# A change to a kernel

A Trainium2 kernel in raw Bass. Each change is traced through the code before it is run; then its result is given, and at the end why.

## The inputs

From the reference program:

~~~python
D_MODEL = 2048
BATCH = 1
SEQ = 256
DEPTH = 1
GRID_W = 64
MIX_WIDTH = D_MODEL
CONV_WIDTH = MIX_WIDTH // 2
NA_HEADS = 16
NA_HEAD_DIM = (MIX_WIDTH - CONV_WIDTH) // NA_HEADS
NA_WIDTH = NA_HEADS * NA_HEAD_DIM
CONV_KERNEL = 31
WIN_ROWS_MAX = 8
WIN_COLS = 16
D_FF = 4 * D_MODEL
IN_COLS = 2 * CONV_WIDTH + 3 * NA_WIDTH
RMS_EPS = 1e-6
LN_EPS = 1e-5
NEG_INF = -1e30
H_A = 8
DQK_A = 128
DV_A = 256
D_A = H_A * DV_A
QK_A = H_A * DQK_A
CHUNK = 64
CONV_K = 4
H_B = 16
D_NOPE = 128
D_ROPE = 64
D_HQK = D_NOPE + D_ROPE
D_VB = 128
D_B = H_B * D_VB
Q_LORA = 512
KV_LORA = 512
Q_BLOCK = 128
ROPE_THETA = 10000.0
EPS = 1e-6
NEG_INF_2 = -1e30
SPLIT_SIZES = (QK_A, QK_A, D_A, D_A, H_A, H_A, D_A, Q_LORA, KV_LORA, D_ROPE, D_B, D_MODEL, D_MODEL)
N_IN = sum(SPLIT_SIZES)
_drawn_inputs = setup_inputs
def setup_inputs(seed=0):
    out = dict(first_inputs(seed))
    for name, value in second_inputs(seed + 1).items():
        if name != "x":
            out[name + "_2"] = value
    return out
def setup_inputs(seed=0):
    import zlib
    import numpy as np
    out = dict(_drawn_inputs(seed))
    spreads = {}
    factors = {'b_dw': 4.26,
     'conv_ln_b': 7.153,
     'rpb': 8.0,
     'norm_g_2': 8.0,
     'mlstm_norm_g_2': 8.0,
     'q_lat_g_2': 8.0,
     'kv_lat_g_2': 8.0,
     'q_norm_g_2': 8.0,
     'k_norm_g_2': 8.0}
    for name, (base, spread) in spreads.items():
        noise = np.random.default_rng([zlib.crc32(name.encode()), seed]).standard_normal(out[name].shape)
        drawn = base * np.exp(spread * noise) if base else spread * noise
        out[name] = __import__('jax').numpy.asarray(drawn.astype(out[name].dtype))
    for name, factor in factors.items():
        out[name] = (out[name] * factor).astype(out[name].dtype)
    return out
~~~

## The kernel

This version passes the check below. Parts that the changes do not touch are left out, as marked.

~~~python
from contextlib import ExitStack
from dataclasses import dataclass
import numpy as np
import concourse.bass as bass
from concourse import mybir
F32 = mybir.dt.float32
F32R = mybir.dt.float32r
I32 = mybir.dt.int32
ALU = mybir.AluOpType
ACT = mybir.ActivationFunctionType
AX = mybir.AxisListType
P = 128
NB = 512
# ... lines 14 to 26 left out
C_ID, C_MASK, C_MASKT, C_INVF = 0, 128, 512, 640
# ... lines 28 to 44 left out
    def add(*a, **k):
        out.append(Stripe(*a, **k))
# ... lines 47 to 112 left out
        s.first, s.last, s.pair = u, u + s.kts // s.per - 1, i % 2
# ... lines 114 to 117 left out
        self.part, self.slot = part, -2
# ... lines 119 to 121 left out
class Later:
    def __init__(self, earlier, base):
        later = isinstance(earlier, Later)
        self.sem, self.base = (earlier.sem, earlier.base + base) if later else (earlier, base)
class Waits:
    def __init__(self, engine):
        self.engine, self.past = engine, {}
    def wait_ge(self, sem, value):
        if isinstance(sem, Later):
            sem, value = sem.sem, sem.base + value
        if value > self.past.get(sem.name, 0):
            self.engine.wait_ge(sem, value)
            self.past[sem.name] = value
# ... lines 135 to 141 left out
def two_blocks(nc, d, out):
    with ExitStack() as ctx:
        def sb(name, shape, dt=F32):
            return ctx.enter_context(nc.sbuf_tensor(name, shape, dt))
        def sem(name):
            return ctx.enter_context(nc.semaphore(name))
# ... lines 148 to 150 left out
        ta_hi, ta_lo = sb("ta_hi", [P, 16, 256], F32R), sb("ta_lo", [P, 16, 256], F32R)
# ... lines 152 to 156 left out
        CST = sb("cst", [P, NCST])
# ... lines 158 to 161 left out
        sps = [ctx.enter_context(nc.psum_tensor(f"s{i}", [P, NB], F32)) for i in range(4)]
        def ar(a, n):
            return AR[:, a - 4096:a - 4096 + n]
        def vec(name, i=0, n=1, parts=P):
            a = VEC[name][0] + i
            return VC[0:parts, a:a + n]
# ... lines 168 to 175 left out
        ident = CST[:, C_ID:C_ID + P]
# ... lines 177 to 183 left out
        def E(name):
            return 2 * by[name].last + 1
# ... lines 186 to 201 left out
        XR = ar(4096, 4096).rearrange("p (t n) -> p t n", t=2)
# ... lines 203 to 230 left out
        RS = {}
# ... lines 232 to 239 left out
        na_mx, na_sm, na_rc = ([stat(2) for _ in range(4)] for _ in range(3))
        gqk = stat(1)
        uN, eN, kss = stat(16), stat(16), stat(2)
        ml_dn, ml_ss, ml_t1, ml_sc = ([stat(2) for _ in range(2)] for _ in range(4))
        lat_ss = [stat(2) for _ in range(2)]
        ssq, ssr, ssk = ([stat(16).rearrange("p (t h) -> p t h", t=2) for _ in range(2)] for _ in range(3))
        at_mx, at_nb, at_sm, at_rc = ([stat(2) for _ in range(3)] for _ in range(4))
# ... lines 247 to 253 left out
        d_gs = [sem(f"d_gs{i}") for i in range(4)]
        d_ly, d_lg = [sem(f"d_ly{i}") for i in range(2)], [sem(f"d_lg{i}") for i in range(2)]
        d_lx = [sem(f"d_lx{i}") for i in range(4)]
        d_out = sem("d_out")
# ... lines 258 to 264 stand in the diff
            "up_t", "sm_t", "row_t", "row_n", "ml_s", "ml_o", "ml_t")
        act_own, x_h, x_sq, gate_t, a_c, u_c, cv0, qk_e, qk_c = sems(
            "act_own", "x_h", "x_sq", "gate_t", "a_c", "u_c", "cv0", "qk_e", "qk_c")
        v_e, na_e, na_tc, na_x, ya_h, ln_c, ln_z, ln_th, yc_h = sems(
# ... lines 269 to 275 left out
        rs_in, r_half, dve_own, x_l, u_d, cv, upad, na_m, na_r = sems(
            "rs_in", "r_half", "dve_own", "x_l", "u_d", "cv", "upad", "na_m", "na_r")
        ya_l, ln_b, ln_n, ln_y, yc_l, mx_b, mx_a, x_a, up_s, up_l = sems(
            "ya_l", "ln_b", "ln_n", "ln_y", "yc_l", "mx_b", "mx_a", "x_a", "up_s", "up_l")
# ... lines 280 to 287 left out
        at_s = Later(na_s, 16)
        at_t = Later(na_t, 16)
        at_o = Later(na_o, 16)
        qk2_t = Later(qk_t, 8)
        uq_t = Later(qk2_t, 8)
        lat_t = Later(u_t, 4)
        qr_t = Later(ya_t, 4)
        kr_t = Later(ln_t, 4)
        uk_t = Later(ln2_t, 4)
        ao_t = Later(up_t, 32)
        yt_t = Later(x_t, 16)
        at_e = Later(na_e, 16)
# ... lines 300 to 313 stand in the diff
        va_e = Later(ln_z, 4)
        oa_t = Later(ln_th, 4)
        ga_t = Later(gate_t, 2)
        za_e = Later(a_c, 2)
        zb_e = Later(za_e, 4)
        gb_t = Later(ga_t, 4)
        yb_m = Later(mx_a, 6)
        yb_s = Later(ln_y, 4)
        dn_q = Later(mx_q, 8)
        out_a = Later(ln_b, 4)
        ORDER = ["r0", "ln", "mix0", "mix1", "x1", "dn0", "dn1", "x2", *(f"ml{h}" for h in range(8)), "lat0", "lat1", "q0", "k00", "k01",
                 "q1", "k10", "k11"]
        RSI = {n: i + 1 for i, n in enumerate(ORDER)}
        def ready(q, st, kt, t):
            n, p = st.name, kt // 2
            if st.T == "A":
                a = 0 if st.weight == "w_in" else X1 if st.weight == "w_up" else X2
# ... lines 331 to 340 stand in the diff
            elif n[0:3] == "mix":
                q.wait_ge(ya_h, p - 3)
                q.wait_ge(ya_l, p - 3)
            elif n[0:4] == "down":
                q.wait_ge(up_h, 4 * int(n[4]) + p % 4 + 1)
                q.wait_ge(up_l, 4 * int(n[4]) + p % 4 + 1)
            elif n[0:2] == "ya":
                q.wait_ge(ml_h, p + 1)
                q.wait_ge(ml_l, p + 1)
            elif n[0:2] == "yb":
# ... lines 351 to 381 left out
        B1, B2 = by["up00"].first, by["qk20"].first
# ... lines 383 to 388 left out
        def slots_and_splits():
            at = {}
            for v in range(NU):
                at.setdefault(2 * v - 9 if v < RING else done_slot(v - RING), []).append(v)
            return [(slot, at.get(slot, [])) for slot in range(-9, total_slots)]
        LN = E("v1") + 2
        NA0 = [E("v0") - 4 + 6 * i for i in range(8)] + [E("v1") + (-4, 0, 12, 16, 20, 24, 28, 32)[i] for i in range(8)]
        YA0 = [NA0[7] + 8, NA0[15] + 8]
        LNS = [LN, LN, LN + 1, LN + 1, LN + 4, LN + 4, LN + 6, LN + 6]
# ... lines 398 to 406 left out
        use = [(E(f"a{k // 2}") + 6 + k % 2, "u", k) for k in range(4)]
        use += [(E(("q0", "k0", "q1", "k1")[k // 2]) + 2 + k % 2, "qk", k) for k in range(8)]
        use += [(LNS[k], "ln", k) for k in range(8)]
# ... lines 410 to 413 left out
        use += [(E(f"uqn{k // 4}{k // 2 % 2}") + 2 + 2 * (k % 2), "uq", k) for k in range(8)]
        use += [(E(f"ukn{k // 4}{k // 2 % 2}") + 8 + 2 * (k % 2), "uk", k) for k in range(8)]
        use += [(E(f"ukn{k // 2}1") + 13 + k % 2, "kr", k) for k in range(4)]
        use += [(AO0[k // 2] + 2 * (k % 2), "ao", k) for k in range(8)]
# ... lines 418 to 424 stand in the diff
            empty = {b: [] for b in range(4)}
            def bank(b, *until):
                for s, v in empty[b]:
                    q.wait_ge(s, v)
                empty[b] = list(until)
                return sps[b]
            def turn(b, src, pair):
                for k in range(2):
                    for t in range(2):
                        c = (2 * pair + k) * P
                        ins = e.transpose(b[:, k * 256 + t * P:k * 256 + (t + 1) * P], src[:, t, c:c + P], ident)
                return ins
            def dense(u, j, tiles=(0, 1)):
                st = unit_of[u]
                kt = st.t0 + (u - st.first) * st.per + j
                c = st.cols
                first, last = u == st.first and j == 0, u == st.last and j == st.per - 1
# ... lines 442 to 446 left out
                for t in tiles:
                    ready(q, st, kt, t)
                hi, lo = (ta_hi, ta_lo) if st.T == "A" else (tb_hi, tb_lo)
# ... lines 450 to 509 left out
            def ya_side():
                for n in range(2):
                    for pair in range(2):
                        yield YA0[n] + 2 * pair
                        b = bank(TBK["ya", 2 * n + pair], (ya_h, 2 * n + pair + 1), (ya_l, 2 * n + pair + 1))
                        q.wait_ge(na_x, 8 * (n + 1))
                        turn(b, SG[2 + n], pair).then_inc(ya_t, 1)
            def ln_side():
                for g in range(4):
                    yield LNS[g]
                    t, hf = g // 2, g % 2
                    b = bank(TBK["ln", g], (ln_b, g + 1))
                    q.wait_ge(cv, 240)
                    for k in range(4):
                        ins = e.transpose(b[:, k * P:(k + 1) * P], CV[:, 4 * hf + k, t * P:(t + 1) * P], ident)
                    ins.then_inc(ln_t, 1)
                for pair in range(4):
                    yield LNS[4 + pair]
                    b = bank(TBK["ln", 4 + pair], (ln_z, pair + 1))
                    q.wait_ge(ln_n, 1)
                    turn(b, LNN, pair).then_inc(ln2_t, 1)
# ... lines 531 to 538 stand in the diff
                    ins.then_inc(x_t, 1)
            def up_side():
                for i in range(16):
                    for pair in range(2):
                        yield E(f"up{i // 2}{i % 2}") + 3 + pair
                        k = 2 * i + pair
                        b = bank(k % 4, (up_h, k + 1), (up_l, k + 1))
                        q.wait_ge(up_s, i + 1)
                        turn(b, SG[i % 4], pair).then_inc(up_t, 1)
            def qk2_side():
                for n in range(4):
                    for pair in range(2):
                        yield E(f"qk2{n}") + 2 + 4 * pair
                        b = bank(TBK["qk2", 2 * n + pair], (qk2_p, 2 * n + pair + 1))
                        q.wait_ge(qk2_e, n + 1)
                        turn(b, SG[(0, 2, 3, 0)[n]], pair).then_inc(qk2_t.sem, 1)
            def row_side():
                yield E("small") + 6
                b = bank(0, (sm_c, 1))
                q.wait_ge(sm_e, 1)
                for t in range(2):
                    ins = e.transpose(b[:, 80 * t:80 * t + 80], STG[1][0:80, t * P:(t + 1) * P], ident[0:80, 0:80])
                ins.then_inc(sm_t, 1)
                yield E("small") + 10
                b = bank(1, (row_i, 1))
                q.wait_ge(sm_c, 1)
                for g in range(2):
                    for t in range(2):
                        ins = e.matmul(b[0:8, g * 256 + t * P:g * 256 + (t + 1) * P], SM[:, t, 8 * g:8 * g + 8], ident,
# ... lines 568 to 678 left out
            def y_side():
                for n in range(4):
                    for pair in range(2):
# ... lines 682 to 685 left out
                        turn(b, SG[2 + n % 2], pair).then_inc(yt_t.sem, 1)
# ... lines 687 to 710 left out
        def act(e):
# ... lines 712 to 714 left out
            def square_sum(src, into, s, value):
                if junk_at[0] is not None:
                    q.wait_ge(*junk_at[0])
                e.activation(junk[:, 0:src.shape[1]], src, ACT.Square, accum_out=into).then_inc(s.sem if isinstance(s, Later) else s, 1)
                junk_at[0] = (s, value)
# ... lines 720 to 735 left out
            def split(u):
# ... lines 737 to 740 left out
                e.activation(whi[u % RING][:, 0:n], raw[u % RAW][:, 0:n], ACT.Copy).then_inc(s_hi, 1)
            def x_side():
                for p in range(8):
# ... lines 744 to 746 left out
                    for k in range(2):
                        ins = e.activation(ta_hi[:, 2 * p + k, :], XT[:, 2 * p + k, :], ACT.Copy,
                                           scale=vec("pre_mix_g", 2 * p + k))
                    ins.then_inc(x_h, 1)
# ... lines 751 to 764 left out
            def u_side():
                for n in range(2):
                    for pair in range(2):
# ... lines 768 to 770 left out
                        e.activation(UT[:, ct:ct + 2, 15:271], two(b), ACT.Copy).then_inc(u_c, 1)
# ... lines 772 to 775 left out
                    for ct in range(4 * n, 4 * n + 4):
                        e.activation(CV[:, ct, :], UT[:, ct, 0:256], ACT.Identity, scale=vec("w_dw", ct * 31),
                                     bias=vec("b_dw", ct)).then_inc(cv0, 1)
            def qk_side():
                for m, name in enumerate(("q0", "k0", "q1", "k1")):
                    yield E(name)
                    q.wait_ge(s_mm, mm_of(name))
                    q.wait_ge(rs_out, RSI["r0"])
# ... lines 784 to 787 left out
                    copy_scaled(by[name], SG[m % 2], RS["r0"][1]).then_inc(qk_e, 1)
                    for pair in range(2):
# ... lines 790 to 792 left out
                        q.wait_ge(x_sq, 8)
                        e.activation((KT1 if m % 2 else QT1)[:, ct:ct + 2, :], two(b), ACT.Copy,
                                     scale=1.0 if m % 2 else 0.125).then_inc(qk_c, 1)
            def v_side():
                for n in range(2):
                    yield E(f"v{n}")
                    q.wait_ge(s_mm, mm_of(f"v{n}"))
                    q.wait_ge(rs_out, RSI["r0"])
                    copy_scaled(by[f"v{n}"], V1[:, :, n * 512:(n + 1) * 512], RS["r0"][1]).then_inc(v_e, 1)
            def na_side():
                parts = [(NA0[i], "e", i) for i in range(16)] + [(NA0[i] + 4, "c", i) for i in range(16)]
                for slot, part, i in sorted(parts + [(NA0[i] + 6, "x", i) for i in range(16)]):
# ... lines 805 to 814 left out
                    elif part == "c":
# ... lines 816 to 818 left out
                        e.activation(na_tb[i % 2], sps[1][:, :], ACT.Copy).then_inc(na_tc, 1)
                    else:
# ... lines 821 to 824 left out
                        for h in range(2):
                            ins = e.activation(SG[2 + n][:, it, c0 + 64 * h:c0 + 64 * h + 64],
                                               sps[1][:, h * P + 64 * h:h * P + 64 * h + 64], ACT.Copy,
                                               scale=na_rc[k][:, h:h + 1])
# ... lines 829 to 836 left out
            def ln_side():
                for g in range(4):
# ... lines 839 to 842 left out
                    e.activation(LNN[:, t, hf * 512:(hf + 1) * 512], sps[b][:, :], ACT.Copy).then_inc(ln_c, 1)
                for two_at in (0, 2):
                    yield LNS[4 + two_at]
                    for pair in (two_at, two_at + 1):
# ... lines 847 to 852 left out
                        for k in range(2):
                            ct = 2 * pair + k
                            ins = e.activation(z[:, k * 256:(k + 1) * 256], sps[b][:, k * 256:(k + 1) * 256], ACT.Identity,
                                               scale=vec("ln_g", ct), bias=vec("ln_b", ct))
                        ins.then_inc(ln_z, 1)
                        q.wait_ge(ln_z, pair + 1)
                        e.activation(z[:, 512:1024], z[:, 0:512], ACT.Tanh, scale=0.5).then_inc(ln_th, 1)
                    for pair in (two_at, two_at + 1):
                        z = STG[pair % 2]
                        q.wait_ge(ln_y, pair + 1)
                        e.activation(tb_hi[:, 2 * pair:2 * pair + 2, :], z[:, 0:512].rearrange("p (k n) -> p k n", k=2),
                                     ACT.Copy, scale=0.5).then_inc(yc_h, 1)
            def mix_side():
                for n in range(4):
# ... lines 867 to 871 left out
                    elif n == 2:
# ... lines 873 to 876 left out
                for n in range(2):
                    yield E(f"mixq{n}")
                    q.wait_ge(mx_a, n + 1)
                    for t in range(2):
                        square_sum(FN[:, t, n * 512:(n + 1) * 512], mix_ss[:, 2 * n + t:2 * n + t + 1], mx_q, 2 * n + t + 1)
            def norm_side(b, base, last, added, squared, ss_of, gname, ss):
                def squares(t):
                    for m, n in enumerate(last):
                        k = len(last) * t + m
                        q.wait_ge(added[0], added[1] + k + 1)
                        square_sum(FN[:, t, n * 512:(n + 1) * 512], ss_of[:, 2 * n + t:2 * n + t + 1], squared[0],
# ... lines 888 to 908 stand in the diff
                return ins
            def up_side():
                for i in range(16):
                    st = by[f"up{i // 2}{i % 2}"]
                    yield E(st.name)
                    q.wait_ge(s_mm, st.last + 1)
                    q.wait_ge(rs_out, RSI["x1"])
                    if i < 2:
                        q.wait_ge(yc_l, 3 + i)
                    elif i == 2:
                        q.wait_ge(mx_b, 4)
                    elif i == 3:
# ... lines 921 to 923 left out
                    for t in range(2):
                        ins = e.activation(SG[i % 4][:, t], gps[st.pair][t][:, :], ACT.Relu, scale=RS["x1"][1][:, t:t + 1])
# ... lines 926 to 932 left out
            def down_side():
                for n in range(4):
                    yield E(f"down0{n}")
                    q.wait_ge(s_mm, mm_of(f"down0{n}"))
                    q.wait_ge(x_a, 8)
# ... lines 938 to 949 left out
            def qk2_side():
                for n in range(4):
                    st, b = by[f"qk2{n}"], (0, 2, 3, 0)[n]
                    yield E(st.name)
                    q.wait_ge(s_mm, st.last + 1)
                    q.wait_ge(rs_out, RSI["x2"])
                    q.wait_ge(*((up_t, 32), (up_t, 32), (up_t, 32), (qk2_t, 2))[n])
                    copy_scaled(st, SG[b], RS["x2"][1]).then_inc(qk2_e, 1)
                    for pair in range(2):
# ... lines 959 to 962 left out
                        q.wait_ge(x_a, 16)
                        if k >= 2:
                            q.wait_ge(qk2_r, k - 1)
                        e.activation(pre[:, :, 3:259], two(bk), ACT.Copy).then_inc(qk2_p, 1)
# ... lines 967 to 969 left out
                        e.activation(pre[:, :, 3:259], QK2[:, ct:ct + 2, :], ACT.Tanh, scale=0.5).then_inc(qk2_th, 1)
            def row_side():
# ... lines 972 to 974 left out
                e.activation(STG[1][0:80, 0:256], gps[by["small"].pair][0][0:80, 0:256], ACT.Copy).then_inc(sm_e, 1)
                yield E("small") + 6
                q.wait_ge(sm_t, 1)
                q.wait_ge(rs_out, RSI["x2"])
# ... lines 979 to 988 left out
                q.wait_ge(act_own, own.then(e.activation(ab, ab, ACT.Exp, scale=-1.0)))
# ... lines 990 to 992 left out
                e.activation(ROWS[7], ROWS[7], ACT.Exp, scale=-1.0).then_inc(row_x, 1)
            def va_side():
                for n in range(4):
                    st = by[f"va{n}"]
                    yield E(st.name)
                    q.wait_ge(s_mm, st.last + 1)
                    q.wait_ge(rs_out, RSI["x2"])
                    q.wait_ge(x_a, 16)
                    for t in range(2):
                        ins = e.activation(V2[:, t, 2 * n:2 * n + 2, 0:256],
                                           gps[st.pair][t][:, :].rearrange("p (h n) -> p h n", h=2), ACT.Copy,
                                           scale=RS["x2"][1][:, t:t + 1])
# ... lines 1005 to 1024 left out
            def ml_side():
                for n in range(4):
# ... lines 1027 to 1030 left out
                    for slot, part, h in sorted(parts):
# ... lines 1032 to 1045 left out
                        else:
                            k = 2 * n + h
                            q.wait_ge(ml_t, k + 1)
                            q.wait_ge(s_mm, mm_of("down73"))
# ... lines 1050 to 1059 left out
            def lat_side():
                for w, name in enumerate(("cq", "ckv")):
# ... lines 1062 to 1064 left out
                    copy_scaled(by[name], SG[w], RS["x2"][1]).then_inc(lat_e, 1)
# ... lines 1066 to 1095 left out
            def uqr_side():
                for hf in range(2):
# ... lines 1098 to 1105 left out
                    for pair in range(2):
# ... lines 1107 to 1113 left out
                        e.activation(HQR[:, 2 * pair:2 * pair + 2, :], two(b), ACT.Copy).then_inc(qr_c.sem, 1)
            def uqn_side():
                for i in range(4):
                    st = by[f"uqn{i // 2}{i % 2}"]
                    yield E(st.name)
                    q.wait_ge(s_mm, st.last + 1)
# ... lines 1120 to 1122 left out
                    for pair in range(2):
# ... lines 1124 to 1131 left out
                        e.activation(HQT[:, c:c + 2, :], two(b), ACT.Copy, scale=gqk).then_inc(uq_c.sem, 1)
            def ukn_side():
                for i in range(4):
# ... lines 1135 to 1137 left out
                    q.wait_ge(s_mm, st.last + 1)
# ... lines 1139 to 1141 left out
            def key_side():
                for i in range(4):
                    hf, n = i // 2, i % 2
                    st = by[f"ukn{hf}{n}"]
                    for pair in range(2):
# ... lines 1147 to 1151 left out
                        e.activation(HKT[:, c:c + 2, :], two(b), ACT.Copy).then_inc(uk_c, 1)
# ... lines 1153 to 1161 left out
            def uv_side():
                for i in range(4):
                    st = by[f"uv{i // 2}{i % 2}"]
                    yield E(st.name)
                    q.wait_ge(s_mm, st.last + 1)
# ... lines 1167 to 1172 left out
            def at_side():
                parts = [(AT0[i], "e", i) for i in range(16)] + [(AT0[i] + 4, "c", i) for i in range(16)]
                for slot, part, i in sorted(parts):
# ... lines 1176 to 1178 left out
                    if part == "e":
                        q.wait_ge(at_b, i + 1)
                        for t, (a, z) in enumerate(((0, 128), (128, 384))):
                            ins = e.activation(pb[:, a:z], pb[:, a:z], ACT.Exp, bias=at_nb[i % 3][:, t:t + 1],
                                               scale=sc[:, t, h:h + 1], accum_out=at_sm[i % 3][:, t:t + 1])
                        ins.then_inc(at_e.sem, 1)
                    else:
# ... lines 1186 to 1188 left out
                        e.activation(at_tb[i % 3], sps[1][:, 0:384], ACT.Copy).then_inc(at_c.sem, 1)
# ... lines 1190 to 1197 left out
            def y_side():
                for n in range(4):
                    for pair in range(2):
                        yield E(f"yb1{n}") + 3 + pair
                        k = 2 * n + pair
                        q.wait_ge(yt_t, k + 1)
                        q.wait_ge(s_mm, mm_of("gb3"))
                        turn_hi(ta_hi, 4 * n + 2 * pair, k % 4, 0.5).then_inc(yt_h.sem, 1)
            e.dma_start(CST[:, :], d["cst"]).then_inc(d_cst, 16)
            e.dma_start(VC[:, :], d["vec"]).then_inc(d_vec, 16)
# ... lines 1208 to 1222 left out
        def dve(e):
# ... lines 1224 to 1227 left out
            def low(u):
# ... lines 1229 to 1233 left out
                e.tensor_tensor(l, r, h.bitcast(F32), ALU.subtract).then_inc(s_lo, 1)
# ... lines 1235 to 1245 left out
            def mean_of(ss4, ss, name):
                q.wait_ge(dve_own, own.then(e.tensor_reduce(ss, ss4.rearrange("p (c t) -> p t c", t=2), AX.X, ALU.add)))
                e.tensor_scalar(RS[name][0], ss, 1.0 / 2048, 1e-6, ALU.mult, ALU.add).then_inc(rs_in, 1)
            def x_side():
                for p in range(8):
                    yield 2 * p - 9
                    q.wait_ge(x_h, p + 1)
                    for k in range(2):
                        kt = 2 * p + k
                        ins = e.scalar_tensor_tensor(ta_lo[:, kt, :], XT[:, kt, :], vec("pre_mix_g", kt),
                                                     ta_hi[:, kt, :].bitcast(F32), ALU.mult, ALU.subtract)
                    ins.then_inc(x_l, 1)
                yield 13
                q.wait_ge(x_sq, 8)
                mean_of(ss4_x, ss_x, "r0")
                yield E("gate0")
                q.wait_ge(x_l, 8)
                e.memset(UT[:, :, 0:15], 0.0)
                e.memset(UT[:, :, 271:286], 0.0).then_inc(upad, 1)
                q.wait_ge(rs_out, RSI["r0"])
                e.tensor_scalar(r0h, RS["r0"][1], 0.5, None, ALU.mult).then_inc(r_half, 1)
# ... lines 1267 to 1312 left out
            def ln_side():
                for g in range(4):
# ... lines 1315 to 1317 left out
                    e.bn_stats(ln6[t][:, 6 * hf:6 * hf + 6], sps[TBK["ln", g]][:, :]).then_inc(ln_b, 1)
# ... lines 1319 to 1323 left out
                    ins = e.tensor_scalar(RS["ln"][0][:, t:t + 1], lnmv[t][:, 1:2], 1e-5, None, ALU.add)
                ins.then_inc(rs_in, 1)
                q.wait_ge(rs_out, RSI["ln"])
                for t in range(2):
                    ins = e.tensor_scalar(LNN[:, t], LNN[:, t], lnmv[t][:, 0:1], RS["ln"][1][:, t:t + 1], ALU.subtract, ALU.mult)
                ins.then_inc(ln_n, 1)
                for two_at in (0, 2):
# ... lines 1331 to 1336 left out
                    for pair in (two_at, two_at + 1):
                        z = STG[pair % 2][:, 0:512].rearrange("p (k n) -> p k n", k=2)
                        q.wait_ge(yc_h, pair + 1)
                        e.scalar_tensor_tensor(tb_lo[:, 2 * pair:2 * pair + 2, :], z, 0.5,
                                               tb_hi[:, 2 * pair:2 * pair + 2, :].bitcast(F32), ALU.mult,
                                               ALU.subtract).then_inc(yc_l, 1)
            def gain(n, tiles=(0, 1)):
                for t in tiles:
                    f = FN[:, t, n * 512:(n + 1) * 512]
                    ins = e.tensor_tensor(f, f, PG[:, n * 512:(n + 1) * 512], ALU.mult)
                return own.then(ins)
            def add_psum(st, n, tiles=(0, 1)):
                for t in tiles:
                    f = FN[:, t, n * 512:(n + 1) * 512]
# ... lines 1351 to 1357 stand in the diff
                        k = len(last) * t + m
                        if t == 0:
                            q.wait_ge(half_mm, halves + m + 1)
                        else:
                            q.wait_ge(s_mm, st.last + 1)
                        if names[0] == "mixq":
                            q.wait_ge(mx_b, n + 1)
                        else:
                            q.wait_ge(dn_a, 24 + n)
                        add_psum(st, n, (t,)).then_inc(added[0], 1)
# ... lines 1368 to 1417 stand in the diff
                    st = by[f"mixc{n}"]
                    yield E(st.name)
                    q.wait_ge(s_mm, st.last + 1)
                    q.wait_ge(mx_c, n + 1)
# ... lines 1422 to 1425 left out
                gained = [0]
                for n in range(2):
                    st = by[f"mixq{n}"]
                    yield E(st.name)
                    q.wait_ge(s_mm, st.last + 1)
# ... lines 1431 to 1436 left out
                    gained[0] = gain(n)
                yield from norm_side(B1, X1, (2, 3), (mx_a, 2), (mx_q, 4), 0, ("mixq", "mix"), mix_ss, "pre_mlp_g",
                                     (x1_ss, ss_x1, "x1"), gained)
# ... lines 1440 to 1450 left out
            def down_side():
                gained = [0]
                for c in range(1, 8):
                    for n in range(4 if c < 7 else 3):
                        st = by[f"down{c}{n}"]
                        yield E(st.name)
                        q.wait_ge(s_mm, st.last + 1)
# ... lines 1458 to 1470 left out
                q.wait_ge(rs_out, RSI["x2"])
                e.tensor_scalar(r2h, RS["x2"][1], 0.5, None, ALU.mult).then_inc(r_half, 1)
# ... lines 1473 to 1506 left out
            def qk2_side():
                yield E("qk20") - 2
                q.wait_ge(x_a, 16)
# ... lines 1510 to 1512 left out
                for n in range(4):
                    for pair in range(2):
                        yield E(f"qk2{n}") + 2 + 4 * pair
                        p, ct = 2 * n + pair, 4 * n + 2 * pair
# ... lines 1517 to 1523 stand in the diff
                                w, src, o = vec("conv_w", (ct + k) * 4 + m), pre[:, k, m:m + 256], QK2[:, ct + k, :]
                                if m == 0:
                                    ins = e.tensor_scalar(o, src, w, None, ALU.mult)
                                else:
# ... lines 1528 to 1534 left out
            def row_side():
                li, fp, ab, lf, F, u, M, en, one = ROWS
                gb = vec("gb", 0, 2, 8)
                yield E("small") + 8
                q.wait_ge(x_a, 16)
                ones = own.then(e.memset(one, 1.0))
                kr, gk = SM[:, :, 16:80], vec("gkr", 0, 64)
# ... lines 1542 to 1554 left out
                e.tensor_scalar(fp, sps[1][0:8, 256:512], gb[:, 1:2], None, ALU.add).then_inc(row_i, 1)
# ... lines 1556 to 1558 left out
                q.wait_ge(dve_own, own.then(e.scalar_tensor_tensor(lf, fp, 0.0, ab, ALU.min, ALU.subtract)))
                q.wait_ge(dve_own, ones)
                q.wait_ge(dve_own, own.then(e.tensor_tensor_scan(F, one, lf, 0.0, ALU.mult, ALU.add)))
                q.wait_ge(dve_own, own.then(e.tensor_tensor(u, li, F, ALU.subtract)))
# ... lines 1563 to 1567 left out
                e.tensor_copy(eN, sps[0][:, 16:32]).then_inc(row_d, 1)
# ... lines 1569 to 1576 left out
            def ml_side():
                mk = CST[:, C_MASKT:C_MASKT + P].unsqueeze(1).to_broadcast([P, 2, P])
                for n in range(4):
# ... lines 1580 to 1583 left out
                    for slot, part, h in sorted(parts):
                        yield slot
                        i = h % 2
                        t1, sc, dn, ss = ml_t1[i], ml_sc[i], ml_dn[i], ml_ss[i]
                        if part == "a":
# ... lines 1589 to 1592 left out
                            e.tensor_tensor(E3[:, 0:3:2, :], mk, sps[1][:, 0:256].rearrange("p (c n) -> p c n", c=2),
                                            ALU.subtract).then_inc(ml_a, 1)
# ... lines 1595 to 1600 left out
                        elif part == "x":
# ... lines 1602 to 1612 left out
                            q.wait_ge(dve_own, own.then(e.tensor_tensor(t1, t1, ss, ALU.mult)))
# ... lines 1614 to 1626 left out
            def ya2_side():
                for n in range(4):
                    st, b = by[f"ya{n}"], SG[2 + n % 2]
                    yield E(st.name)
                    q.wait_ge(s_mm, st.last + 1)
# ... lines 1632 to 1660 left out
            squares = []
            def head_squares(b, heads, into, s, value):
                if squares:
                    q.wait_ge(*squares.pop())
# ... lines 1665 to 1710 left out
            def ukn_side():
                for i in range(4):
# ... lines 1713 to 1728 left out
                    if n == 1:
                        yield E(st.name) + 8
                        q.wait_ge(krope, 1)
                        q.wait_ge(*squares.pop())
# ... lines 1733 to 1739 left out
            def at_side():
                parts = [(AT0[i], "m", i) for i in range(16)] + [(AT0[i], "r", i) for i in range(16)]
                for slot, part, i in sorted(parts + [(AT0[i] + 6, "x", i) for i in range(16)]):
# ... lines 1743 to 1745 left out
                    if part == "m":
# ... lines 1747 to 1750 left out
                        e.tensor_tensor(pb, sps[0][:, 0:384], CST[:, C_MASK:C_MASK + 384], ALU.add).then_inc(at_m.sem, 1)
# ... lines 1752 to 1779 left out
            def y_side():
                for part in range(2):
                    for n in range(4):
# ... lines 1783 to 1785 left out
                        q.wait_ge(s_mm, st.last + 1)
# ... lines 1787 to 1793 left out
                        if part == 1:
                            for pair in range(2):
                                yield E(st.name) + 3 + pair
                                i = 2 * n + pair
                                q.wait_ge(yt_h, i + 1)
                                e.scalar_tensor_tensor(ta_lo[:, 2 * i:2 * i + 2, :], two(i % 4), 0.5,
                                                       ta_hi[:, 2 * i:2 * i + 2, :].bitcast(F32), ALU.mult,
                                                       ALU.subtract).then_inc(yt_l.sem, 1)
            def out_side():
                for n in range(4):
                    st, x = by[f"out{n}"], SG[OUT[n]]
                    for t in range(2):
                        if n < 3:
                            yield E(st.name)
                            q.wait_ge(s_mm, st.last + 1)
# ... lines 1809 to 1817 left out
            own.then(e.tensor_tensor(gqk, vec("gqn"), vec("gkn"), ALU.mult))
# ... lines 1819 to 1822 left out
            for slot, units in slots_and_splits():
                for g in sides:
                    g.upto(slot)
# ... lines 1826 to 1829 left out
        def pool(e):
            q = Waits(e)
            before = []
            def alone(ins, s, value):
                ins.then_inc(s, 1)
                before.append((s, value))
            def last_done():
# ... lines 1837 to 1844 stand in the diff
                    yield at[name]
                    v, r = RS[name]
                    q.wait_ge(rs_in, i + 1)
                    last_done()
                    alone(e.tensor_tensor(r, v, half[:, 0:v.shape[1]], ALU.pow), rs_out, i + 1)
            def km_side():
                for pr in range(8):
# ... lines 1852 to 1857 left out
                    for k, (p, c) in enumerate(((0, 0), (64, 256))):
# ... lines 1859 to 1866 left out
            def x_side():
# ... lines 1868 to 1870 left out
                for c in range(4):
                    e.dma_start(XR[:, :, c * 512:(c + 1) * 512], xd[:, :, c * 512:(c + 1) * 512]).then_inc(d_xr, 16)
# ... lines 1873 to 1882 left out
            for slot in range(total_slots):
                for g in sides:
                    g.upto(slot)
            for g in sides:
                g.upto(END)
        def sync(e):
# ... lines 1889 to 1900 left out
                return d[name][n].rearrange("p (t n) -> p t n", t=2)
            def gain_side():
                yield E("down10")
                q.wait_ge(x_a, 8)
# ... lines 1905 to 1912 stand in the diff
                    yield E(f"ya{n}")
                    q.wait_ge(ya_y, n + 1)
                    e.dma_start(kept("ys", n), SG[2 + n % 2]).then_inc(d_ys[n], 16)
                for n in range(4):
# ... lines 1917 to 1919 left out
            def y_side():
                for k in range(8):
# ... lines 1922 to 1933 left out
                    elif k in (4, 5):
                        q.wait_ge(d_ys[k - 2], 32)
                    elif k > 5:
                        q.wait_ge(yt_t, 2 * (k - 6) + 2)
# ... lines 1938 to 1974 left out
        def _(eng):
            sync(eng)
        @block.scalar
        def _(eng):
            act(eng)
        @block.vector
        def _(eng):
            dve(eng)
        @block.gpsimd
        def _(eng):
            pool(eng)
        @block.tensor
        def _(eng):
# ... lines 1988 to 2073 left out
~~~

## The check

Each version is built for the chip and then run in the instruction-level simulator with its race detector on. The run must end, and the outputs must be finite and agree with the reference within bounds. A version can fail by a data race, a semaphore race, a deadlock, NaN or inf, wrong values, a read of memory that it has not written, or a refusal by the build. The simulator fills memory that was never written with NaN and refuses most reads of bytes that still belong to an earlier tile.

## Change 1, to the kernel above

~~~diff
--- before.py
+++ after.py
@@ -258,7 +258,7 @@
         s_hi, s_lo, s_mm, half_mm = sem("w_hi"), sem("w_lo"), sem("mm_unit"), sem("half_mm")
         def sems(*names):
             return (sem(n) for n in names)
-        X1, X2 = 8, 16
+        X1, X2 = 8, 24
         x_t, u_t, qk_t, na_s, na_t, na_o, ya_t, ln_t, ln2_t = sems(
             "x_t", "u_t", "qk_t", "na_s", "na_t", "na_o", "ya_t", "ln_t", "ln2_t")
         up_t, sm_t, row_t, row_n, ml_s, ml_o, ml_t = sems(
@@ -300,14 +300,14 @@
         at_c = Later(na_tc, 16)
         uq_e = Later(qk_e, 4)
         uq_c = Later(qk_c, 8)
-        yt_h = Later(x_h, 24)
+        yt_h = Later(x_h, 40)
         lat_h = Later(ya_h, 4)
         qr_c = Later(u_c, 4)
         ao_h = Later(up_h, 32)
         uk_e = Later(ln_c, 4)
         at_m = Later(na_m, 16)
         at_r = Later(na_r, 16)
-        yt_l = Later(x_l, 24)
+        yt_l = Later(x_l, 40)
         lat_l = Later(ya_l, 4)
         ao_l = Later(up_l, 32)
         uv_e = Later(v_e, 2)
@@ -331,10 +331,12 @@
                 if st.weight == "w_out_2":
                     q.wait_ge(yt_h, p + 1)
                     q.wait_ge(yt_l, p + 1)
+                elif a:
+                    q.wait_ge(x_h, a + 2 * NORM_AT[t, p // 2] + p % 2 + 1)
+                    q.wait_ge(x_l, a + 2 * NORM_AT[t, p // 2] + p % 2 + 1)
                 else:
-                    i = 4 * t + p // 2 if a else p
-                    q.wait_ge(x_h, a + i + 1)
-                    q.wait_ge(x_l, a + i + 1)
+                    q.wait_ge(x_h, p + 1)
+                    q.wait_ge(x_l, p + 1)
             elif n[0:4] == "mixc":
                 q.wait_ge(yc_h, p + 1)
                 q.wait_ge(yc_l, p + 1)
@@ -418,7 +420,8 @@
         TBK = {(name, k): 2 + i % 2 for i, (_, name, k) in enumerate(sorted(use))}
         UK, GB = (2, 3, 2, 3), (0, 1, 0, 1)
         OUT = (4, 0, 1, 2)
-        NORM_TURNS = ((0, 0, -1), (0, 1, -1), (0, 2, -1), (0, 3, 0), (1, 0, 3), (1, 1, 3), (1, 2, 3), (1, 3, 4))
+        NORM_TURNS = ((0, 0, -2), (0, 1, -1), (1, 0, 2), (1, 1, 3), (0, 2, 4), (1, 2, 5), (0, 3, 8), (1, 3, 9))
+        NORM_AT = {(t, c): i for i, (t, c, _) in enumerate(NORM_TURNS)}
         GQK = 1
         def pe(e):
             q = Waits(e)
@@ -531,8 +534,8 @@
             def norm_side(b, base):
                 for t, c, slot in NORM_TURNS:
                     yield 2 * b + slot
-                    i, k = base - X1 + 4 * t + c, base + 4 * t + c
-                    s = bank(c, (x_h, k + 1), (x_l, k + 1))
+                    i = (0 if base == X1 else 8) + NORM_AT[t, c]
+                    s = bank(NORM_AT[t, c] % 4, (x_h, base + 2 * NORM_AT[t, c] + 2), (x_l, base + 2 * NORM_AT[t, c] + 2))
                     q.wait_ge(x_a, i + 1)
                     for m in range(4):
                         ins = e.transpose(s[:, m * P:(m + 1) * P], XR[:, t, (4 * c + m) * P:(4 * c + m + 1) * P], ident)
@@ -888,21 +891,23 @@
                                    squared[1] + k + 1)
                 yield 2 * b - 5
                 squares(0)
-                for t, c, slot in NORM_TURNS:
+                for i, (t, c, slot) in enumerate(NORM_TURNS):
                     yield 2 * b + slot
-                    q.wait_ge(x_t, base - X1 + 4 * t + c + 1)
+                    if i == 2:
+                        squares(1)
+                    q.wait_ge(x_t, (0 if base == X1 else 8) + i + 1)
                     q.wait_ge(s_mm, mm_of("v1") if base == X1 else mm_of("up71"))
                     for m in range(4):
                         kt = 4 * c + m
-                        ins = e.activation(ta_hi[:, kt, t * P:(t + 1) * P], sps[c][:, m * P:(m + 1) * P], ACT.Copy,
+                        ins = e.activation(ta_hi[:, kt, t * P:(t + 1) * P], sps[i % 4][:, m * P:(m + 1) * P], ACT.Copy,
                                            scale=vec(gname, kt))
-                    ins.then_inc(x_h, 1)
-                    if (t, c) == (0, 0):
-                        squares(1)
+                        if m % 2:
+                            ins.then_inc(x_h, 1)
                 for c in range(4):
-                    yield 2 * b + 6 + c
+                    yield 2 * b + 10 + c
                     for t in range(2):
-                        square_sum(XR[:, t, c * 512:(c + 1) * 512], ss[:, 2 * c + t:2 * c + t + 1], x_sq, base + 2 * c + t + 1)
+                        square_sum(XR[:, t, c * 512:(c + 1) * 512], ss[:, 2 * c + t:2 * c + t + 1], x_sq,
+                                   (8 if base == X1 else 16) + 2 * c + t + 1)
             def copy_scaled_one(st, dst):
                 for t in range(2):
                     ins = e.activation(dst[:, t], gps[st.pair][t][:, :], ACT.Copy)
@@ -1351,7 +1356,6 @@
                     ins = e.tensor_tensor(f, f, gps[st.pair][t][:, :], ALU.add)
                 return ins
             def norm_side(b, base, last, added, squared, halves, names, ss_of, gname, ss, gained):
-                a = base - X1
                 def finish(t):
                     for m, n in enumerate(last):
                         st = by[names[0] + str(n)]
@@ -1368,50 +1372,58 @@
                 def root(t):
                     q.wait_ge(squared[0], squared[1] + len(last) * (t + 1))
                     mean_of_tile(ss_of, t, names[1] + str(t))
-                    q.wait_ge(added[0], added[1] + len(last) * (t + 1))
-                    for n in last:
-                        gained[0] = gain(n, (t,))
                 def add(t, c):
                     xc, f = (v[:, t, c * 512:(c + 1) * 512] for v in (XR, FN))
+                    if c in last:
+                        q.wait_ge(added[0], added[1] + len(last) * (t + 1))
+                        gained[0] = gain(c, (t,))
                     q.wait_ge(rs_out, RSI[names[1] + str(t)])
                     q.wait_ge(dve_own, gained[0])
                     q.wait_ge(d_xr, 64)
                     e.scalar_tensor_tensor(xc, f, RS[names[1] + str(t)][1], xc, ALU.mult, ALU.add).then_inc(x_a, 1)
                 def low_of(t, c):
-                    q.wait_ge(x_h, base + 4 * t + c + 1)
+                    i = NORM_AT[t, c]
                     for m in range(4):
                         kt = 4 * c + m
-                        ins = e.scalar_tensor_tensor(ta_lo[:, kt, t * P:(t + 1) * P], sps[c][:, m * P:(m + 1) * P],
+                        q.wait_ge(x_h, base + 2 * i + m // 2 + 1)
+                        ins = e.scalar_tensor_tensor(ta_lo[:, kt, t * P:(t + 1) * P], sps[i % 4][:, m * P:(m + 1) * P],
                                                      vec(gname, kt), ta_hi[:, kt, t * P:(t + 1) * P].bitcast(F32), ALU.mult,
                                                      ALU.subtract)
-                    ins.then_inc(x_l, 1)
+                        if m % 2:
+                            ins.then_inc(x_l, 1)
                 yield 2 * b - 5
                 finish(0)
                 root(0)
+                yield 2 * b - 4
                 add(0, 0)
                 add(0, 1)
                 yield 2 * b - 3
-                add(0, 2)
-                add(0, 3)
+                low_of(0, 0)
                 yield 2 * b - 1
-                low_of(0, 0)
                 finish(1)
                 low_of(0, 1)
                 root(1)
+                yield 2 * b
+                add(1, 0)
+                add(1, 1)
+                yield 2 * b + 2
+                low_of(1, 0)
+                yield 2 * b + 3
+                low_of(1, 1)
+                yield 2 * b + 4
+                add(0, 2)
                 low_of(0, 2)
-                yield 2 * b
+                yield 2 * b + 5
+                add(1, 2)
+                low_of(1, 2)
+                yield 2 * b + 8
+                add(0, 3)
                 low_of(0, 3)
-                add(1, 0)
-                yield 2 * b + 1
-                for c in range(1, 4):
-                    add(1, c)
-                yield 2 * b + 3
-                for c in range(3):
-                    low_of(1, c)
-                yield 2 * b + 4
+                yield 2 * b + 9
+                add(1, 3)
                 low_of(1, 3)
-                yield 2 * b + 9
-                q.wait_ge(x_sq, base + 8)
+                yield 2 * b + 13
+                q.wait_ge(x_sq, 16 if base == X1 else 24)
                 mean_of(*ss)
             def mix_side():
                 for n in range(4):
@@ -1517,7 +1529,7 @@
                         pre = PRE[p % 2]
                         q.wait_ge(qk2_p, p + 1)
                         q.wait_ge(dve_own, zeroed)
-                        q.wait_ge(x_sq, X2 + 8)
+                        q.wait_ge(x_sq, 24)
                         q.wait_ge(d_x2s, 64)
                         for m in range(4):
                             for k in range(2):
@@ -1837,8 +1849,8 @@
                 if before:
                     q.wait_ge(*before.pop())
             def root_side():
-                at = {"r0": 13, "ln": LN + 2, "mix0": 2 * B1 - 5, "mix1": 2 * B1 - 1, "x1": 2 * B1 + 9,
-                      "dn0": 2 * B2 - 5, "dn1": 2 * B2 - 1, "x2": 2 * B2 + 9,
+                at = {"r0": 13, "ln": LN + 2, "mix0": 2 * B1 - 5, "mix1": 2 * B1 - 1, "x1": 2 * B1 + 13,
+                      "dn0": 2 * B2 - 5, "dn1": 2 * B2 - 1, "x2": 2 * B2 + 13,
                       "lat0": E("cq"), "lat1": E("ckv"), "q0": E("uqn01"), "k00": E("ukn00"), "k01": E("ukn01"),
                       "q1": E("uqn11"), "k10": E("ukn10"), "k11": E("ukn11"), **{f"ml{h}": ML0[h] + 4 for h in range(8)}}
                 for i, name in enumerate(ORDER):
@@ -1905,8 +1917,8 @@
                 e.dma_start(PG, d["post_mlp_g"]).then_inc(d_pg2, 16)
             def x2_side():
                 for c in range(4):
-                    yield E("down73") + 3 * c
-                    q.wait_ge(x_a, 8 + 4 + c + 1)
+                    yield E("down73") + 4 + 3 * c
+                    q.wait_ge(x_a, 8 + NORM_AT[1, c] + 1)
                     e.dma_start(kept("x2s", c), XR[:, :, c * 512:(c + 1) * 512]).then_inc(d_x2s, 16)
             def spill_side():
                 for n in range(4):
~~~

### Trace

1. The hunks, in order.
 - `X2` goes from 16 to 24; this shifts targets on `x_h` and `x_l`.
 - `yt_h` and `yt_l` bases go from 24 to 40.
 - `ready`: for normed operands, targets become `a + 2 * NORM_AT[t, p // 2] + p % 2 + 1`.
 - `NORM_TURNS` is reordered and respaced; `NORM_AT` is new.
 - PE `norm_side`: bank `NORM_AT[t, c] % 4`, released on `base + 2 * NORM_AT + 2`.
 - ACT `norm_side`: `squares(1)` moves to `i == 2`, reads come from `sps[i % 4]`, `x_h` rises after `m` = 1 and `m` = 3, and the `x_sq` squares move later.
 - DVE `norm_side`: gain moves into `add`, `low_of` waits per half, and the order is new.
 - DVE `qk2_side`: literal 24. Pool: roots `x1` and `x2` at +13. Sync: `x2_side` waits by `NORM_AT`.

2. Semaphore totals. On `x_h` the first `x_side` gives 8, the first norm 8 turns × 2 = 16 (total 24), the second 16 more (total 40). `X1, X2 = 8, 24` and base 40 agree. `x_l` has the same counts. `x_t` still rises once per turn, 8 per norm, so `Later(x_t, 16)` holds. `x_sq` rises 8 per phase: 8, 16, 24. The squares' junk value, `(8 if base == X1 else 16) + 2 * c + t + 1`, runs 9..16 and 17..24, matching the waits 16 and 24.

3. Does `x_a` follow the turn order? DVE adds run (0,0), (0,1), (1,0), (1,1), (0,2), (1,2), (0,3), (1,3). `NORM_AT` numbers them 0..7 in that order, and PE waits `x_a, i + 1`. In `x2_side`, c=0 waits 8+2+1=11, after both tiles of chunk 0; c=1 waits 12; c=2 waits 14; c=3 waits 16. All four close.

4. `ready` by hand for `up00`, t=0. p=0: turn 0, target 8+0+0+1=9. p=1: 10. p=4: c=2, turn 4, 8+8+1=17. p=7: turn 6, 8+12+2=22. For t=1, p=7: turn 7, 24. ACT raises `x_h` after m=1 (kt 4c, 4c+1) and m=3, which is exactly pair p. `low_of` does the same for `x_l`.

5. Do the new turn slots come after the dense work that needs them? `x_side` runs p at slot 2p-9 beside unit p's split at 2v-9, which points to one pair per unit and two slots per unit. Then p=4 falls at 2b+8 and p=6 at 2b+12, while turns (0,2), (1,2) sit at +4, +5 and (0,3), (1,3) at +8, +9. Pairs 2 and 3 come before these, with (1,1) at +3. Tile 1 of pairs 0 and 1 must be issued later than 2b, as it had to be when turn (1,0) stood at +3; it now stands at +2. The PE issue loop is left out, but nothing printed contradicts this.

6. Can moving `squares(1)` close a cycle? DVE `root(1)` at 2b-1 waits for ACT squares now issued at 2b+2. ACT first needs `x_t` of turns 0 and 1; these need `x_a` 1 and 2, done at 2b-4. ACT also needs weight-ring releases for slots up to 2b+1. `finish(1)` stands before `root(1)`, so the accumulators are drained and the squares have their operands. No printed wait comes back to `root(1)`. `low_of(0, 0)` at 2b-3 waits for a PE turn at 2b-2, which itself needs `x_a` 1. No cycle appears.

7. DVE order in `add`. For c=2 or 3, `added` is awaited, `gain(c, (t,))` multiplies FN, and `dve_own` reaches `gained[0]` before the add. The gain overwrites FN that ACT's `squares(t)` reads, but `root(t)` waited for `squared` earlier in DVE's program. PG is reloaded only after `x_a` 8, so after the last gain. These orders hold.

8. PSUM banks between turns. Turns 0..7 use banks 0,1,2,3,0,1,2,3. Turn 4 in bank 0 waits `x_h` and `x_l` at base+2, both halves of turn 0. Turn 7 is released at base+16, which is 24 and 40. PE therefore never overwrites a bank still being read. `up_side` first takes a bank at E+3, after turn 7.

9. PSUM inside one turn. ACT issues four activations reading `sps[i % 4][:, m * P:(m + 1) * P]`; `if m % 2: ins.then_inc(x_h, 1)` raises after m=1, then m=2 and m=3 read the same bank. DVE now waits `q.wait_ge(x_h, base + 2 * i + m // 2 + 1)`. For turn 0 of the first norm, m=0 needs 9, met when ACT finishes m=1. DVE then reads `sps[0][:, 0:128]` while ACT reads `sps[0][:, 256:384]`. Is anything between them? The removed wait was `x_h, base + 4 * t + c + 1`, raised only after ACT's m=3. No other wait links DVE's m=0 and m=1 to ACT's m=2 and m=3.

10. Does read against read matter? The columns differ, yet one F32 tile of 512 columns is one 2 KiB bank over all 128 partitions. The Trainium skill's PSUM page says any two of TensorE, ScalarE and VectorE on one bank × quadrant at once raise `PSUM_COLLISION`, reads against reads and disjoint columns included, with the hardware neither stalling nor arbitrating. The passing code looks careful here: `bank(TBK["ln", g], (ln_b, g + 1))` releases on DVE's `ln_b` alone although ACT's `ln_c` copy reads that bank too, which implies that DVE waits for ACT there.

11. Is the overlap real on the schedule? In `low_of(0, 0)` DVE has already stopped at this wait, since its slot 2b-3 precedes the PE turn at 2b-2. ACT goes straight from m=1 to m=2 with nothing between. The accesses overlap in turn 0, and the pattern recurs in all eight turns of both norms.

12. Two remaining places. `ta_hi` halves read by DVE are complete when `x_h` rises, because the skill calls ScalarE's queue strict FIFO and the increment fires on completion. ACT's late squares at 2b+10 to 2b+13 follow its `x_t` waits, so XR is final.

13. Weighing: counts, order of turns, banks across turns and the moved squares all close. What is left is step 9: ACT and DVE reading one PSUM bank with nothing ordering them, met first in turn 0 of the first norm. It is real by the chip's rule; the doubt is whether the check flags two reads. The forecast is a PSUM bank conflict; if two reads are let through, nothing else printed fails.

Verdict before the run: it fails with a data race (chance of passing: 44 in 100).

### Result

The version failed with a data race.

~~~text
PsumBankConflict: PSUM bank conflict (core 0): DVE READ(s0) and the earlier Activation READ(s0) both use PSUM bank 4, partitions 0-31, and nothing orders them: the earlier instruction is Activation instruction #304 and engine DVE is only synchronized with Activation instructions through #302.
Prior Instruction I-3018 : ACT Activation out=[dt.float32r@ta_hi_set+768:[[4096, 128], [1, 128]]] in=[dt.float32@s0_set+384:[[512, 128], [1, 128]], 0, dt.float32@vc_set+19:[[540, 128], [1, 1]], 0] func=ActivationFunctionType.Copy  update:S[x_h]++1
Current Instruction I-6650 : DVE TensorScalarPtr wait:S[x_h]>=9 out=[dt.float32r@ta_lo_set:[[4096, 128], [1, 128]]] in=[dt.float32@s0_set:[[512, 128], [1, 128]], dt.float32@vc_set+16:[[540, 128], [1, 1]], dt.float32@ta_hi_set:[[4096, 128], [1, 128]]] op0=AluOpType.mult reverse0=False op1=AluOpType.subtract reverse1=False apply_transpose=False is_tensor_scalar_addr=False is_scalar_tensor_tensor=True is_tensor_tensor_scan=False negate_second_output=False 
~~~

## Trying a fix

Step 9 found this fault. The message shows DVE waiting for `x_h` >= 9 and reading `s0` from column 0, while Activation #304 (m=3) reads `s0` from column 384, ordered only through #302 (m=1). A repair must make DVE's first read wait for the turn's second increment, 10 here; `low_of` serves every turn.

~~~diff
--- before.py
+++ after.py
@@ -1386,5 +1386,5 @@
                     for m in range(4):
                         kt = 4 * c + m
-                        q.wait_ge(x_h, base + 2 * i + m // 2 + 1)
+                        q.wait_ge(x_h, base + 2 * i + 2)
                         ins = e.scalar_tensor_tensor(ta_lo[:, kt, t * P:(t + 1) * P], sps[i % 4][:, m * P:(m + 1) * P],
                                                      vec(gname, kt), ta_hi[:, kt, t * P:(t + 1) * P].bitcast(F32), ALU.mult,
~~~

The target base + 2 * i + 2 is raised on completion of ACT's m=3, so all four ACT reads of a bank precede DVE's first. No count changes, PE still gets `x_h` and `x_l` per pair, and ACT's m=2 and m=3 wait for nothing of DVE, so the wait adds no cycle. The remaining risk is a fault hidden behind the first: `squares(1)` at 2b+2 against `root(1)` at 2b-1, or the left-out PE loop with the new slots. Chance of passing: 85 in 100.

The patched version passed the check.

The run confirms that waiting for both increments of a turn removes the conflict, and that no second fault stood behind it in the simulator; the patched version was not run on a chip. The patch cures the fault. It gives up the overlap of DVE's first two reads with ACT's last two, so a turn's first `x_l` also waits for ACT's m=3, though `x_l` still rises per pair. No other printed place needs the same mend. The "must" before the run is too wide: a layout that put the two halves of a turn in different banks would also keep the reads apart.

## Why change 1 failed

The deciding rule stands in the message and in the Trainium skill's PSUM page: two engines may not use one bank × quadrant at once, disjoint columns and two reads included. Before the change one increment per turn, after ACT's last read, kept DVE out of the bank. By that page the chip is exposed too: reads that overlap in time raise `PSUM_COLLISION` and mostly return wrong data (not run).

The trace in hindsight. The forecast was right; step 9 decided it. Step 13's doubt, "whether the check flags two reads", is settled: it does. Step 5 rested on the PE issue loop and step 6 partly on ring releases, both left out; step 10's remark on the `ln` banks inferred a wait that is not printed. Step 7's "c=2 or 3" is printed for the first norm only: for the second norm the printed `down_side` of DVE takes `down72` itself, and the call that gives that norm its `last` is left out. Step 11 read slot numbers as times; slots order each engine's own program, and the message shows only that nothing orders the two reads. The failing run stopped at the conflict and said nothing of a deadlock; the patched version ran to its end with the new slots and the moved `squares(1)` in place.

To carry over. When an increment is moved earlier inside a group of PSUM accesses so that another engine can start sooner, check whether the group's remaining accesses share a bank and a 32-partition quadrant with those of the engine released; different columns do not separate them.
